# Retuned DMA cost model, op ranks, early buffer rings and low-part engine choice in the planned hybrid RWKV/attention layer

A Trainium2 kernel in Tile, reviewed for correctness before it was run.

## The reference

~~~python
import math
import jax
import jax.numpy as jnp
from jax import lax
D_MODEL = 1024
BATCH = 1
SEQ = 1024
DEPTH = 1
HEAD_DIM = 64
D_MIX = D_MODEL
RWKV_WIDTH = D_MIX // 2
ATTN_WIDTH = D_MIX - RWKV_WIDTH
RWKV_HEADS = RWKV_WIDTH // HEAD_DIM
ATTN_HEADS = ATTN_WIDTH // HEAD_DIM
W_LORA = max(32, int(round(1.8 * RWKV_WIDTH ** 0.5 / 32)) * 32)
A_LORA = max(32, int(round(1.8 * RWKV_WIDTH ** 0.5 / 32)) * 32)
G_LORA = max(32, int(round(0.6 * RWKV_WIDTH ** 0.8 / 32)) * 32)
RWKV_COLS = 3 * RWKV_WIDTH + W_LORA + A_LORA + G_LORA
ATTN_COLS = 3 * ATTN_WIDTH
PROJ_COLS = RWKV_COLS + ATTN_COLS
D_FF = -(-8 * D_MODEL // (3 * 128)) * 128
CONV_WIDTH = 3
ROPE_THETA = 500000.0
ROT_DIM = HEAD_DIM // 4
DILATED_PATTERNS = ((128, 1), (512, 4), (2048, 16))
ATTN_BLOCK = 128
NORM_EPS = 1e-6
GN_EPS = 64e-5
kernel_name = 'hymba_rwkv7_dilated_convffn'
def _rmsnorm(x, gain):
    xf = x.astype(jnp.float32)
    y = xf * lax.rsqrt(jnp.mean(xf * xf, axis=-1, keepdims=True) + NORM_EPS)
    return (y * gain.astype(jnp.float32)).astype(x.dtype)
def _token_shift(t):
    return jnp.pad(t, ((0, 0), (1, 0), (0, 0)))[:, :-1]
def _partial_rotary(x, positions):
    half = ROT_DIM // 2
    inv_freq = ROPE_THETA ** (-jnp.arange(half, dtype=jnp.float32) * 2.0 / ROT_DIM)
    ang = positions.astype(jnp.float32)[:, None] * inv_freq[None, :]
    cos = jnp.cos(ang)[None, :, None, :]
    sin = jnp.sin(ang)[None, :, None, :]
    xf = x[..., :ROT_DIM].astype(jnp.float32)
    x1, x2 = xf[..., :half], xf[..., half:]
    rot = jnp.concatenate([x1 * cos - x2 * sin, x2 * cos + x1 * sin], axis=-1)
    return jnp.concatenate([rot.astype(x.dtype), x[..., ROT_DIM:]], axis=-1)
def _banded_causal_attention(q, k, v, span):
    B, H, G, L, hd = q.shape
    n_blk = -(-L // ATTN_BLOCK)
    pad = n_blk * ATTN_BLOCK - L
    cfg = ((0, 0), (0, 0), (0, 0), (0, pad), (0, 0))
    q, k, v = (jnp.pad(t, cfg).reshape(B, H, G, n_blk, ATTN_BLOCK, hd) for t in (q, k, v))
    def with_prev(t):
        prev = jnp.pad(t, ((0, 0), (0, 0), (0, 0), (1, 0), (0, 0), (0, 0)))[:, :, :, :-1]
        return jnp.concatenate([prev, t], axis=4)
    kb, vb = with_prev(k), with_prev(v)
    s = jnp.einsum('bhgnqd,bhgnkd->bhgnqk', q, kb, preferred_element_type=jnp.float32) / math.sqrt(hd)
    blk = jnp.arange(n_blk)[:, None, None] * ATTN_BLOCK
    qpos = blk + jnp.arange(ATTN_BLOCK)[None, :, None]
    kpos = blk - ATTN_BLOCK + jnp.arange(2 * ATTN_BLOCK)[None, None, :]
    dist = qpos - kpos
    valid = (dist >= 0) & (dist <= span) & (kpos >= 0)
    s = jnp.where(valid, s, -jnp.inf)
    m = jnp.max(s, axis=-1, keepdims=True)
    p = jnp.exp(s - m)
    den = jnp.sum(p, axis=-1, keepdims=True)
    o = jnp.einsum('bhgnqk,bhgnkd->bhgnqd', p, vb.astype(jnp.float32)) / den
    lse = (m + jnp.log(den))[..., 0]
    o = o.reshape(B, H, G, n_blk * ATTN_BLOCK, hd)[:, :, :, :L]
    lse = lse.reshape(B, H, G, n_blk * ATTN_BLOCK)[..., :L]
    return o, lse
def _dilated_attention(q, k, v):
    B, S, H, hd = q.shape
    q, k, v = (t.transpose(0, 2, 1, 3) for t in (q, k, v))
    outs, lses = [], []
    for window, dil in DILATED_PATTERNS:
        L = S // dil
        def by_stride(t):
            return t.reshape(B, H, L, dil, hd).transpose(0, 1, 3, 2, 4)
        o, lse = _banded_causal_attention(by_stride(q), by_stride(k), by_stride(v), window // dil)
        outs.append(o.transpose(0, 1, 3, 2, 4).reshape(B, H, S, hd))
        lses.append(lse.transpose(0, 1, 3, 2).reshape(B, H, S))
    wts = jax.nn.softmax(jnp.stack(lses), axis=0)
    o = jnp.sum(wts[..., None] * jnp.stack(outs), axis=0)
    return o.transpose(0, 2, 1, 3)
def _rwkv7_scan(r, decay, k, v, kk, a):
    def step(state, inp):
        r_t, w_t, k_t, v_t, kk_t, a_t = inp
        sa = jnp.einsum('bhvk,bhk->bhv', state, -kk_t)
        state = (state * w_t[:, :, None, :]
                 + sa[..., None] * (kk_t * a_t)[:, :, None, :]
                 + v_t[..., None] * k_t[:, :, None, :])
        y = jnp.einsum('bhvk,bhk->bhv', state, r_t)
        return state, y
    B, S, H, N = r.shape
    xs = tuple(jnp.swapaxes(t, 0, 1) for t in (r, decay, k, v, kk, a))
    init = jnp.zeros((B, H, N, N), jnp.float32)
    _, ys = lax.scan(step, init, xs)
    return jnp.swapaxes(ys, 0, 1)
def _rwkv7_mixer(p, shift_mix, w0, w_lora_up, a0, a_lora_up, g_lora_up, k_k, k_a, r_k, ln_x_w, ln_x_b):
    B, S, _ = p.shape
    f32 = jnp.float32
    p = p + (_token_shift(p) - p) * shift_mix
    idx = [RWKV_WIDTH, 2 * RWKV_WIDTH, 3 * RWKV_WIDTH, 3 * RWKV_WIDTH + W_LORA, 3 * RWKV_WIDTH + W_LORA + A_LORA]
    r, k, v, wd, ad, gd = jnp.split(p, idx, axis=-1)
    w_log = -jax.nn.softplus(-(w0 + jnp.tanh(wd) @ w_lora_up)) - 0.5
    decay = jnp.exp(-jnp.exp(w_log.astype(f32)))
    a = jax.nn.sigmoid(a0 + ad @ a_lora_up)
    g = jax.nn.sigmoid(gd) @ g_lora_up
    def heads(t):
        return t.reshape(B, S, RWKV_HEADS, HEAD_DIM).astype(f32)
    kk = heads(k * k_k)
    kk = kk / jnp.maximum(jnp.sqrt(jnp.sum(kk * kk, axis=-1, keepdims=True)), 1e-12)
    k = k * (1.0 + (a - 1.0) * k_a)
    rh, kh, vh, ah, wh = heads(r), heads(k), heads(v), heads(a), heads(decay)
    y = _rwkv7_scan(rh, wh, kh, vh, kk, ah)
    mu = jnp.mean(y, axis=-1, keepdims=True)
    var = jnp.mean(jnp.square(y - mu), axis=-1, keepdims=True)
    y = ((y - mu) * lax.rsqrt(var + GN_EPS)).reshape(B, S, RWKV_WIDTH) * ln_x_w + ln_x_b
    bonus = jnp.sum(rh * kh * r_k.astype(f32), axis=-1, keepdims=True) * vh
    y = y + bonus.reshape(B, S, RWKV_WIDTH)
    return (y * g).astype(p.dtype)
def _causal_dwconv(t, w, b):
    out = lax.conv_general_dilated(t, w[:, None, :], window_strides=(1,), padding=[(CONV_WIDTH - 1, 0)],
                                   dimension_numbers=('NWC', 'WIO', 'NWC'), feature_group_count=t.shape[-1])
    return out + b
def setup_inputs(seed: int = 0) -> dict:
    key = jax.random.key(seed)
    ks = jax.random.split(key, 24)
    f32 = jnp.float32
    L = DEPTH
    def normal(k, shape, scale):
        return jax.random.normal(k, shape, f32) * scale
    return {
        'x': normal(ks[0], (BATCH, SEQ, D_MODEL), 1.0),
        'mix_norm_gain': 1.0 + normal(ks[1], (L, D_MODEL), 0.02),
        'w_in': normal(ks[2], (L, D_MODEL, PROJ_COLS), D_MODEL ** -0.5),
        'rwkv_shift_mix': jax.random.uniform(ks[3], (L, RWKV_COLS), f32),
        'w0': jax.random.uniform(ks[4], (L, RWKV_WIDTH), f32, -4.0, 0.0),
        'w_lora_up': normal(ks[5], (L, W_LORA, RWKV_WIDTH), 0.1),
        'a0': normal(ks[6], (L, RWKV_WIDTH), 0.1),
        'a_lora_up': normal(ks[7], (L, A_LORA, RWKV_WIDTH), 0.1),
        'g_lora_up': normal(ks[8], (L, G_LORA, RWKV_WIDTH), G_LORA ** -0.5),
        'k_k': 0.85 + normal(ks[9], (L, RWKV_WIDTH), 0.02),
        'k_a': 1.0 + normal(ks[10], (L, RWKV_WIDTH), 0.02),
        'r_k': normal(ks[11], (L, RWKV_HEADS, HEAD_DIM), 0.1),
        'ln_x_w': 1.0 + normal(ks[12], (L, RWKV_WIDTH), 0.02),
        'ln_x_b': normal(ks[13], (L, RWKV_WIDTH), 0.02),
        'attn_norm_gain': 1.0 + normal(ks[14], (L, ATTN_WIDTH), 0.02),
        'w_out': normal(ks[15], (L, D_MIX, D_MODEL), D_MIX ** -0.5),
        'ffn_norm_gain': 1.0 + normal(ks[16], (L, D_MODEL), 0.02),
        'w_ffn_up': normal(ks[17], (L, D_MODEL, 2 * D_FF), D_MODEL ** -0.5),
        'ffn_conv_w': normal(ks[18], (L, CONV_WIDTH, D_FF), CONV_WIDTH ** -0.5),
        'ffn_conv_b': normal(ks[19], (L, D_FF), 0.02),
        'w_ffn_down': normal(ks[20], (L, D_FF, D_MODEL), D_FF ** -0.5),
        'final_norm_gain': 1.0 + normal(ks[21], (D_MODEL,), 0.02),
    }
def reference(x, mix_norm_gain, w_in, rwkv_shift_mix, w0, w_lora_up, a0, a_lora_up, g_lora_up,
              k_k, k_a, r_k, ln_x_w, ln_x_b, attn_norm_gain, w_out, ffn_norm_gain, w_ffn_up,
              ffn_conv_w, ffn_conv_b, w_ffn_down, final_norm_gain):
    B, S, _ = x.shape
    positions = jnp.arange(S)
    for l in range(DEPTH):
        h = _rmsnorm(x, mix_norm_gain[l])
        proj = h @ w_in[l]
        p_rwkv, p_attn = proj[..., :RWKV_COLS], proj[..., RWKV_COLS:]
        y_rwkv = _rwkv7_mixer(p_rwkv, rwkv_shift_mix[l], w0[l], w_lora_up[l], a0[l], a_lora_up[l],
                              g_lora_up[l], k_k[l], k_a[l], r_k[l], ln_x_w[l], ln_x_b[l])
        q, k, v = (t.reshape(B, S, ATTN_HEADS, HEAD_DIM) for t in jnp.split(p_attn, 3, axis=-1))
        q = _partial_rotary(q, positions)
        k = _partial_rotary(k, positions)
        o = _dilated_attention(q, k, v)
        o = _rmsnorm(o, attn_norm_gain[l].reshape(ATTN_HEADS, HEAD_DIM)).astype(x.dtype)
        y_attn = o.reshape(B, S, ATTN_WIDTH)
        x = x + jnp.concatenate([y_rwkv, y_attn], axis=-1) @ w_out[l]
        h = _rmsnorm(x, ffn_norm_gain[l])
        gate, val = jnp.split(h @ w_ffn_up[l], 2, axis=-1)
        gate = _causal_dwconv(gate, ffn_conv_w[l], ffn_conv_b[l])
        x = x + (jax.nn.silu(gate) * val) @ w_ffn_down[l]
    return _rmsnorm(x, final_norm_gain)
_first_inputs = setup_inputs
def setup_inputs(seed=0):
    import zlib
    import numpy as np
    out = dict(_first_inputs(seed))
    spreads = {}
    factors = {'w_lora_up': 3.833,
     'a0': 3.667,
     'k_k': 8.0,
     'k_a': 7.763,
     'ln_x_w': 8.0,
     'ln_x_b': 8.0,
     'attn_norm_gain': 5.025,
     'ffn_norm_gain': 4.642,
     'ffn_conv_b': 6.946,
     'final_norm_gain': 2.75}
    for name, (base, spread) in spreads.items():
        noise = np.random.default_rng([zlib.crc32(name.encode()), seed]).standard_normal(out[name].shape)
        drawn = base * np.exp(spread * noise) if base else spread * noise
        out[name] = jnp.asarray(drawn.astype(out[name].dtype))
    for name, factor in factors.items():
        out[name] = (out[name] * factor).astype(out[name].dtype)
    return out
_narrow_inputs = setup_inputs
def setup_inputs(seed=0):
    out = dict(_narrow_inputs(seed))
    wider = {'k_k': 8.73,
     'ln_x_w': 3.67,
     'ln_x_b': 3.45,
     'attn_norm_gain': 3.31,
     'final_norm_gain': 3.09}
    for name, times in wider.items():
        mean = out[name].mean()
        out[name] = (mean + times * (out[name] - mean)).astype(out[name].dtype)
    return out
_drawn_inputs = setup_inputs
def setup_inputs(seed=0):
    import zlib
    import numpy as np
    out = dict(_drawn_inputs(seed))
    spreads = {}
    factors = {}
    for name, (base, spread) in spreads.items():
        noise = np.random.default_rng([zlib.crc32(name.encode()), seed]).standard_normal(out[name].shape)
        drawn = base * np.exp(spread * noise) if base else spread * noise
        out[name] = jnp.asarray(drawn.astype(out[name].dtype))
    for name, factor in factors.items():
        out[name] = (out[name] * factor).astype(out[name].dtype)
    return out
~~~

## The kernel before

This version passed the check below.

Parts that the change does not touch are left out, as marked.

~~~python
import bisect
import math
from contextlib import ExitStack
from itertools import product
import concourse.bass as bass
import concourse.tile as tile
from concourse import mybir
from concourse._compat import with_exitstack
F32 = mybir.dt.float32
F32R = mybir.dt.float32r
AF = mybir.ActivationFunctionType
ALU = mybir.AluOpType
AX = mybir.AxisListType
PSUM = bass.MemoryType.PSUM
DRAM = bass.MemoryType.DRAM
P = 128
S = 1024
D = 1024
KD = D // P
RW = 512
HD = 64
NFT = 4
CH = 64
NCH = S // CH
D_FF = 2816
NF = D_FF // P
RWKV_COLS = 1696
PROJ = 3232
GCOLS = 96
EPS = 1e-6
GN_EPS = 64e-5
DECAY_C = math.exp(-0.5)
NEG = -1.0e30
# ... lines 34 to 42 left out
NPAR = _n
C_ID, C_GM, C_IND, NCONST = 0, 128, 256, 258
def f32(ap):
    return ap.bitcast(F32)
class Op:
    def __init__(self, how, fn, rank, after, bufs, lag, share):
        self.how, self.fn, self.rank, self.lag, self.share = how, fn, rank, lag, share
        self.eng = None
# ... lines 51 to 59 left out
class Plan:
    HOP = {"PE": 0.25, "DVE": 0.2, "ACT": 0.25, "POOL": 0.2, "SP": 0.1}
    SAME = {"PE": 0.0, "DVE": 0.1, "ACT": 0.1, "POOL": 0.1, "SP": 0.0}
    WINDOW, ACTIVE, PATIENCE = 2.5, 0.55, 4.0
# ... lines 64 to 71 left out
    def buf(self, ring, make):
        return Buf(ring, make)
    def op(self, how, fn, rank, after=(), bufs=(), lag=0.0, share=1.0, psum=False):
        o = Op(how, fn, rank, after, list(dict.fromkeys(bufs)), lag, share)
        o.psum = psum
# ... lines 77 to 114 left out
    def run(self, until=None):
        until = list(until) if until is not None else None
        while any(self.todo.values()):
# ... lines 118 to 120 left out
            for eng, ops in self.todo.items():
# ... lines 122 to 127 left out
                if eng == "PE" and ops[i].share < 0.7 and self._cools(ops[i], s):
                    s, i = next(((s, i) for s, i in got if ops[i].share > 0.7), got[0])
                if best is None or s + ops[i].how[eng] * (len(ops[i].how) > 1) < best[0]:
                    best = s + ops[i].how[eng] * (len(ops[i].how) > 1), s, eng, i
            assert best is not None, "the rings are too short"
            _, s, eng, i = best
            o = self.todo[eng][i]
            for e in o.how:
                self.todo[e].remove(o)
            for b in o.bufs:
                if b.t is None:
# ... lines 139 to 142 left out
                    u.append(b)
            o.fn(eng) if len(o.how) > 1 else o.fn()
            o.eng, o.start = eng, s
            self.free[eng] = s + o.how[eng]
            o.end = self.free[eng] + o.lag
            if self.shares(o, eng):
                self.port = max(self.port, self.free[eng])
            if eng == "PE":
                self.last = [*self.last, (s, o.end, o.share)][-12:]
            if eng == "SP":
                self.moved = max(self.moved, self.free[eng] + 0.6) + o.lag
                o.end = self.moved + 0.9
            for u in o.users:
                u.wait -= 1
                if not u.wait:
                    self._ready(u)
def hybrid_layer(tc: tile.TileContext, a, out):
    e = mybir.EngineType
    with tc.manual_schedule(engines={e.PE, e.DVE, e.Activation, e.Pool, e.SP}):
        planned_layer(tc, a, out)
@with_exitstack
def planned_layer(ctx: ExitStack, tc: tile.TileContext, a, out):
# ... lines 165 to 167 left out
    ps = ctx.enter_context(tc.tile_pool(name="ps", bufs=2, space=PSUM))
    dr = ctx.enter_context(tc.tile_pool(name="dr", bufs=1, space=DRAM))
    cp = ctx.enter_context(tc.tile_pool(name="cp", bufs=1))
    st = ctx.enter_context(tc.tile_pool(name="st", bufs=2))
    plan = Plan()
    chain = {}
    PE, DVE, ACT, POOL, SP = "PE", "DVE", "ACT", "POOL", "SP"
    def ring(tag, n, shape, pool, dtype=F32):
# ... lines 176 to 178 left out
        def new(name):
            return plan.buf(tag, lambda: pool.tile(shape, dtype, tag=tag, name=name, bufs=n))
        return new
    def ring2(tag, n, shape, pool):
        new = ring(tag, n, shape, pool)
        return new, lambda name: plan.buf(tag, lambda: pool.tile(shape, F32R, tag=tag, name=name, bufs=n))
# ... lines 185 to 201 left out
    def t_new(name):
        def make():
            pool, tag = b.slot
            return pool.tile([P, 512], F32, tag=tag, name=name)
# ... lines 206 to 217 left out
    LOW = {DVE: 1.14, POOL: 2.3}
    COPY = {ACT: 0.95, DVE: 0.6}
# ... lines 220 to 229 left out
    def either_of(eng):
        return nc.vector if eng == DVE else nc.gpsimd
    def lower(eng, lo, t, hi):
        either_of(eng).tensor_tensor(lo, t, f32(hi), ALU.subtract)
    def load(buf_, out, src, us, rank, after=(), more=()):
        return plan.op({SP: 0.5}, lambda: nc.sync.dma_start(out=out(), in_=src()), rank, after, [buf_, *more], us)
    def fetch(t, src, us, rank, after=()):
        return plan.op({SP: 0.5}, lambda: nc.sync.dma_start(out=t, in_=src), rank, after, lag=us)
    cst = cp.tile([P, NCONST], F32, name="cst")
    par = cp.tile([P, NPAR], F32, name="par")
# ... lines 240 to 242 left out
    half = cp.tile([P, 16], F32, name="half")
    nc.gpsimd.memset(half, -0.5)
    cst_in, par_in = fetch(cst, a["consts"], 0.7, -298), fetch(par, a["params"], 0.3, -294)
    def pc(name, j=0, rows=slice(0, P)):
        o = _off[name] + j
        return par[rows, o : o + 1]
    omm = cp.tile([P, 14], F32, name="omm")
    hp = cp.tile([P, 16], F32, name="hp")
    def derived():
        o = _off["sh_r"]
        nc.vector.tensor_scalar(omm, par[:, o : o + 14], -1.0, 1.0, ALU.mult, ALU.add)
        for i, nm in enumerate(("w0", "a0", "k_a")):
            nc.vector.tensor_scalar_mul(hp[:, 4 * i : 4 * i + 4], par[:, _off[nm] : _off[nm] + 4], 0.5)
        nc.vector.tensor_scalar(hp[:, 12:16], hp[:, 8:12], -1.0, 1.0, ALU.mult, ALU.add)
    g_ = _off["ffng"]
    grow_out = plan.op(
        {SP: 0.5},
        lambda: nc.sync.dma_start(out=grow_d.rearrange("o (k p) -> p (o k)", p=P), in_=par[:, g_ : g_ + KD]), -150, [par_in],
        lag=1.0,
    )
    par_in = plan.op({DVE: 0.5}, derived, -270, [par_in])
    ar_d = dr.tile([NFT, P, 2 * S], F32, name="ar_d")
    bk_d = dr.tile([NFT, P, 2 * S], F32, name="bk_d")
    v_d = dr.tile([NFT, P, S], F32, name="v_d")
    bon_d = dr.tile([NFT, P, S], F32, name="bon_d")
    gate_d = dr.tile([NFT, P, S], F32, name="gate_d")
    yrw_d = dr.tile([NFT, P, S], F32, name="yrw_d")
    yat_d = dr.tile([NFT, P, S], F32, name="yat_d")
    qkv_d = dr.tile([12, P, S], F32, name="qkv_d")
    x1m_d = dr.tile([KD, P, D], F32, name="x1m_d")
    x1_d = dr.tile([KD, P, D], F32, name="x1_d")
    act_d = dr.tile([NF, P, S], F32, name="act_d")
    grow_d = dr.tile([1, D], F32, name="grow_d")
# ... lines 276 to 278 left out
    def norm_turn(nm, g, src, gain, dst, R, jk_n, there=False):
        xs, done = [], []
        for i, (x_, after, bufs) in enumerate(src):
            ss, rs = [st.tile([P, 1], F32, name=f"{t}_{nm}_{g}_{i}", bufs=1) for t in ("ss", "rs")]
            jk = jk_n(f"jk_{nm}_{g}_{i}")
            o = plan.op(
                {ACT: 1.06}, lambda jk=jk, x_=x_, ss=ss: nc.scalar.activation(jk.t, x_(), AF.Square, accum_out=ss), R, after,
                [jk, *bufs],
            )
            o = plan.op(pool(0.72), lambda ss=ss, rs=rs: rstd(rs, ss, D, EPS), R, [o])
            to = bufs[0] if there else jk
            o = plan.op(
                {DVE: 0.67}, lambda to=to, x_=x_, rs=rs: nc.vector.tensor_scalar_mul(to.t, x_(), rs), R, [o], [to, *bufs]
            )
            xs.append(to)
            done.append(o)
        outs = []
        for k in range(KD):
            pt, (hi, lo), by = t_new(f"pt_{nm}_{g}_{k}"), dst(k), pc(gain, k)
            def turn(k=k, pt=pt):
                for i in range(2):
                    nc.tensor.transpose(pt.t[:, i * P : (i + 1) * P], xs[i].t[:, k * P : (k + 1) * P], ident)
            o = plan.op(pe(0.22), turn, R, [*done, cst_in], [pt, *xs])
            o = plan.op(
                {ACT: 0.36, DVE: 0.4}, lambda eng, pt=pt, hi=hi, by=by: scaled(eng, hi, pt.t[:, 0:256], by), R, [o, par_in],
                [pt],
            )
            o2 = plan.op(
                {DVE: 0.4},
                lambda pt=pt, hi=hi, lo=lo, by=by: nc.vector.scalar_tensor_tensor(
                    lo, pt.t[:, 0:256], by, f32(hi), ALU.mult, ALU.subtract
                ),
                R, [o], [pt],
# ... lines 312 to 316 left out
    hpool = right.enter_context(tc.tile_pool(name="hpool", bufs=1, side="right"))
    wpool = right.enter_context(tc.tile_pool(name="wpool", bufs=1, side="right"))
    pin = right.enter_context(tc.tile_pool(name="pin", bufs=2, space=PSUM, side="right"))
    hT_hi = [hpool.tile([P, S], F32R, name=f"hT_hi{k}") for k in range(KD)]
    hT_lo = [hpool.tile([P, S], F32R, name=f"hT_lo{k}") for k in range(KD)]
    prep_pools = ExitStack()
    pxp = prep_pools.enter_context(tc.tile_pool(name="pxp", bufs=4, space=PSUM))
    pa_ = prep_pools.enter_context(tc.tile_pool(name="prepA", bufs=1))
    t_ring((ps, "t"), (pxp, "x"), (pxp, "x"), (ps, "t"), (pxp, "x"), (pxp, "x"))
    pc_ = pa_.tile([P, 384], F32, name="cst2")
    scmask, bones = pc_[:, 0:256], pc_[:, 256:384]
    h_in = []
    with tc.tile_pool(name="xp", bufs=1) as xp:
        x_n, jk_n = ring("x", 7, [P, D], xp), ring("xjk", 1, [P, D], xp)
        for g in range(4):
            src = []
            for i in (2 * g, 2 * g + 1):
                t = x_n(f"x_{i}")
                o = load(t, lambda t=t: t.t, lambda i=i: x_d[i * P : (i + 1) * P, :], 1.46, (-300, -299, -297, -296)[i] if i < 4 else -293 + i)
                src.append((lambda t=t: t.t, [o], [t]))
            sl = slice(g * 256, (g + 1) * 256)
            outs = norm_turn("n1", g, src, "mixg", lambda k: (hT_hi[k][:, sl], hT_lo[k][:, sl]), -280 + g, jk_n, True)
            h_in.append(outs)
        x_last = src[-1][1]
        cst2_in = fetch(pc_, a["consts2"], 0.55, -185, x_last)
        (w_n, wl_n), h_n = ring2("wrl", 3, [P, KD, P], wpool), ring("whi", 2, [P, KD, P], wpool, F32R)
        acc_n = ring("acc", 2, [P, 512], pin)
        spl_n = ring("sph", 2, [P, 512], wpool)
        def in_proj(cols, name, R, evacuate, after=None, Rw=None, twice=False, cut=1):
            raw, hi, lo = w_n(f"wr_{name}"), h_n(f"wh_{name}"), wl_n(f"wl_{name}")
            at, ins, Rw = 0, [], R if Rw is None else Rw
            for c0, n in cols:
                ins.append(
                    load(
                        raw, lambda at=at, n=n: raw.t[:, :, at : at + n],
                        lambda c0=c0, n=n: w_in[:, c0 : c0 + n].rearrange("(k p) c -> p k c", p=P), 1.46 * max(n, 128) / P, Rw,
                        [chain.get("w")],
                    )
                )
                at += n
            r, m = at, at * (1 + twice)
            def wide():
                return raw.t[:, :, None, :r].broadcast_to([P, KD, 2, r]) if twice else raw.t[:, :, :r]
            def parted(t):
                return t[:, :, :m].rearrange("p k (x c) -> p k x c", c=r) if twice else t[:, :, :m]
            Rw = max(Rw, -279.5)
            o = chain["w"] = plan.op(COPY, lambda eng: copy(eng, parted(hi.t), wide()), Rw, ins, [raw, hi, lo])
            o2 = plan.op(
                pool(2.3), lambda: lower(POOL, parted(lo.t), wide(), parted(hi.t)), Rw, [o], [raw, hi, lo]
            )
            outs = []
            for n in range(2):
                acc = acc_n(f"pb_{name}_{n}")
                d, c = None, 1 if n else cut
                for q, k in product(range(c), range(KD)):
                    w = 512 // c
                    ts_, cs = slice(n * 512 + q * w, n * 512 + (q + 1) * w), slice(q * w, (q + 1) * w)
                    def step(k=k, acc=acc, ts_=ts_, cs=cs):
                        nc.tensor.matmul(acc.t[:m, cs], hi.t[:, k, :m], hT_hi[k][:, ts_], start=(k == 0), stop=False)
                        nc.tensor.matmul(acc.t[:m, cs], hi.t[:, k, :m], hT_lo[k][:, ts_], start=False, stop=False)
                        nc.tensor.matmul(acc.t[:m, cs], lo.t[:, k, :m], hT_hi[k][:, ts_], start=False, stop=(k == KD - 1))
                    quarters = range(ts_.start // 256, ts_.stop // 256)
                    d = plan.op(
                        pe(0.69 / c), step, R, [o, o2, d, after, *(x for g in quarters for x in h_in[g][k])], [hi, lo, acc]
                    )
                outs.append(evacuate(n, acc, m, d))
            return outs
        def shift_mix(sh, dst, R, name, bufs=()):
            carry = st.tile([P, 1], F32, name=f"carry_{name}", bufs=1)
            def evacuate(n, acc, m, d):
                mu = par[:m, _off["sh_r"] + sh : _off["sh_r"] + sh + 1]
                c0 = n * 512
                def shifted():
# ... lines 390 to 399 left out
                o = plan.op(
                    {ACT: 0.57, DVE: 0.66},
                    lambda eng: scaled(eng, dst()[:m, c0 : c0 + 512], acc.t[:m], omm[:m, sh : sh + 1]), R, [d, par_in],
                    [acc, *bufs],
                )
# ... lines 405 to 410 left out
        zwa = tmp_n("zwa")
        z_in = in_proj([(1536, 64)], "wa", -200, shift_mix(12, lambda: zwa.t, -200, "wa", [zwa]), None, -298, True, 2)
        xwa = pa_.tile([P, S], F32R, name="xwa")
        def tanh_w():
            for r0 in (0, 64):
                nc.scalar.activation(zwa.t[r0 : r0 + 32, :], zwa.t[r0 : r0 + 32, :], AF.Tanh)
        o = plan.op({ACT: 2.0}, tanh_w, -199, z_in, [zwa])
        o = plan.op(COPY, lambda eng: copy(eng, xwa, zwa.t), -199, [o], [zwa])
        xwa_in = plan.op(LOW, lambda eng: lower(eng, xwa[64:128], zwa.t[64:128], xwa[64:128]), -199, [o], [zwa])
        lwr = tmp_n("lwr")
        lwh = pa_.tile([P, 2, RW], F32R, name="lwh")
        lwl = pa_.tile([P, 2, RW], F32R, name="lwl")
        def flat(t):
            return t.rearrange("p a b -> p (a b)")
        o = load(lwr, lambda: lwr.t, lambda: a["wa_lora"], 1.46, -184, x_last)
        o = plan.op(COPY, lambda eng: copy(eng, flat(lwh), lwr.t), -184, [o], [lwr])
        lw_in = plan.op(LOW, lambda eng: lower(eng, flat(lwl), lwr.t, flat(lwh)), -184, [o], [lwr])
        zg = tmp_n("zg")
        z_in = in_proj([(1600, GCOLS)], "gd", -198, shift_mix(13, lambda: zg.t, -198, "gd", [zg]), None, -288.5)
        gr = slice(0, GCOLS)
        xg = pa_.tile([P, 2, S], F32R, name="xg")
        gl = pa_.tile([P, 2, RW], F32R, name="gl")
        glr = tmp_n("glr")
        o = plan.op({ACT: 1.0}, lambda: nc.scalar.activation(zg.t[gr], zg.t[gr], AF.Tanh, scale=0.5), -197, z_in, [zg])
        o = plan.op({DVE: 0.67}, lambda: nc.vector.tensor_scalar(zg.t[gr], zg.t[gr], 0.5, 0.5, ALU.mult, ALU.add), -197, [o], [zg])
        o = plan.op(COPY, lambda eng: copy(eng, xg[gr, 0], zg.t[gr]), -197, [o], [zg])
        xg_in = plan.op(LOW, lambda eng: lower(eng, xg[gr, 1], zg.t[gr], xg[gr, 0]), -197, [o], [zg])
        o = load(glr, lambda: glr.t[gr, 0:RW], lambda: a["g_lora"], 0.6, -183, x_last)
        o = plan.op(either(512), lambda eng: copy(eng, gl[gr, 0], glr.t[gr, 0:RW]), -183, [o], [glr])
        gl_in = plan.op(
            {DVE: 0.6, POOL: 1.2}, lambda eng: lower(eng, gl[gr, 1], glr.t[gr, 0:RW], gl[gr, 0]), -183, [o], [glr]
        )
        prep_out = []
# ... lines 444 to 455 left out
    pb_ = prep_pools.enter_context(tc.tile_pool(name="prepB", bufs=1))
    pend = cp.tile([P, NFT, NCH], F32, name="pend")
# ... lines 458 to 462 left out
    bones_r = pb_.tile([P, P], F32R, name="bones_r")
    bones_in = plan.op({DVE: 0.2}, lambda: nc.vector.tensor_copy(bones_r, bones), -180, [cst2_in])
    def prep(ft):
        R = -190 + 10 * ft
# ... lines 467 to 502 left out
        rn = st.tile([P, 16], F32, tag="rn", name=f"rn{ft}", bufs=4)
# ... lines 504 to 532 left out
        MUL = {DVE: 1.14, POOL: 2.3}
# ... lines 534 to 578 left out
    def attn_in(j, after=None):
        R = 200 + j
# ... lines 581 to 589 left out
        return in_proj([(RWKV_COLS + j * P, P)], f"at{j}", R, evacuate, after)
    cols_out = {j: attn_in(j) for j in range(12)}
    plan.run(prep_out)
    prep_pools.close()
    NQ, QC, NP = S // P, P // CH, 8 * P // CH
    DEEP = 3
    ers = [slice(e * 64, e * 64 + 64) for e in range(2)]
    hss = [slice(h * 64, h * 64 + 64) for h in range(8)]
    rf = left.enter_context(tc.tile_pool(name="rf", bufs=1))
    rp = left.enter_context(tc.tile_pool(name="rp", bufs=1))
    pxt = left.enter_context(tc.tile_pool(name="pxt", bufs=2, space=PSUM))
    pch = left.enter_context(tc.tile_pool(name="pch", bufs=1, space=PSUM))
    pzu, pzs = pch.tile([P, 512], F32, name="pzu"), pch.tile([P, 512], F32, name="pzs")
    zss = [rp.tile([P, RW], F32, name=f"zs{i}") for i in range(2)]
    states = [rp.tile([P, NFT, P], F32, name=f"state{i}") for i in range(3)]
# ... lines 605 to 609 left out
    bk_n, v_n = ring("BK", 1, [P, NFT * QC, 2, CH], rp), ring("v", 1, [P, NFT, P], rp)
    mk_n, mp_n, tmp_n = ring("mk", 2, [P, 32, 32], rp), ring("mp", 2, [P, 8, 32], rp), ring("itmp", 2, [P, 80], rp)
    inv_n, sm_n = ring("inv", 2, [P, NP, 32], rp), ring("sm", 1, [P, NFT, HD], rp)
    sp_n, y_n = ring("sp", 1, [P, NFT, HD], rp), ring("Y", 2, [P, 8, HD], rf)
    yg_n, yb_n = ring("yg", 1, [P, NFT, P], rf), ring("yb", 1, [P, NFT, P], rf)
    stat_n = ring("stat", 2, [P, 24], rf)
    def unit(q):
        qs = slice(q * P, (q + 1) * P)
        q2 = slice(q * 2 * P, (q + 1) * 2 * P)
        RB, RC, RD, RF = 50 + q, 45 + q, 30 + q, 75 + q
        ar, bk, vt = ar_n(f"AR{q}"), bk_n(f"BK{q}"), v_n(f"v{q}")
        loads = [
            load(
                b, lambda b=b: b.t.rearrange("p (f c) a t -> p f (c a t)", f=NFT),
                lambda src=src: src[:, :, q2].rearrange("f p t -> p f t"), 1.5, RB,
            )
            for b, src in ((bk, bk_d), (ar, ar_d))
        ]
        vload = load(vt, lambda: vt.t, lambda: v_d[:, :, qs].rearrange("f p t -> p f t"), 0.8, RB)
        gm, uv, bkt = gm_n(f"Gm{q}"), uv_n(f"UV{q}"), bkt_n(f"BKt{q}")
        masked = []
        for c in range(QC):
            pg = [t_new(f"pgm{q}_{c}_{e}") for e in range(2)]
            def grams(c=c, pg=pg):
                for ft in range(NFT):
                    for e in range(2):
                        nc.tensor.matmul(
                            pg[e].t[:, ft * P : (ft + 1) * P],
# ... lines 638 to 640 left out
                        )
            g = plan.op(pe(1.1), grams, RB, loads, [bk, ar, *pg, gm], share=0.45)
            for e in range(2):
                def mask(c=c, e=e, pg=pg):
                    nc.vector.tensor_mul(
                        gm.t[:, c].rearrange("p (f e) t -> p f e t", e=2)[:, :, e, :],
                        pg[e].t.rearrange("p (f t) -> p f t", t=P),
                        gmask[:, None, :].broadcast_to([P, NFT, P]),
                    )
                masked.append(plan.op(dve(512), mask, RB, [g], [pg[e], gm]))
        def g3():
            return gm.t.rearrange("p c h t -> p (c h) t")
        blocks = [slice(b * 32, (b + 1) * 32) for b in range(2)]
        md = dr.tile([2, NP, 32, 32], F32, tag="md", name=f"md{q}", bufs=DEEP)
        mdo = dr.tile([2, NP, 32, 32], F32, tag="mdo", name=f"mdo{q}", bufs=DEEP)
        stored = [
            load(gm, lambda b=b: md[b].rearrange("q s t -> s q t"), lambda b=b: g3()[blocks[b], :, blocks[b]], 0.4, RC, masked)
            for b in range(2)
        ]
        zero = [plan.op(pool(1.0), lambda: nc.gpsimd.memset(uv.t[0:64], 0.0), RB, (), [uv])]
        vtr = t_new(f"pv{q}")
        def turn_v():
            for ft in range(NFT):
                nc.tensor.transpose(vtr.t[:, ft * P : (ft + 1) * P], vt.t[:, ft, :], ident)
        o = plan.op(pe(0.43), turn_v, RB, [vload, *zero], [vt, vtr, uv])
        vput = [
            plan.op(
                either(512), lambda eng, e=e: copy(eng, uv.t[64:128, e, :], vtr.t[ers[e], :]), RB, [o], [vtr, uv]
            )
            for e in range(QC)
        ]
        bput = []
        for c in range(QC):
            pt = t_new(f"pbk{q}_{c}")
            def turn_bk(c=c, pt=pt):
                for ft in range(NFT):
                    nc.tensor.transpose(
                        pt.t[:, ft * P : (ft + 1) * P], bk.t[:, ft * QC + c].rearrange("p a t -> p (a t)"), ident
                    )
            o = plan.op(pe(0.43), turn_bk, RB, [loads[0]], [bk, pt, bkt])
            bput.append(
                plan.op(either(512), lambda eng, c=c, pt=pt: copy(eng, bkt.t[:, c, :], pt.t), RB, [o], [pt, bkt])
            )
        mk, mp, tmp = mk_n(f"mk{q}"), mp_n(f"mp{q}"), tmp_n(f"it{q}")
        dealt = mdo.rearrange("b q (j r) t -> r (b q) j t", r=4)
        rss = [slice(r * 32, r * 32 + 32) for r in range(4)]
        copies = []
        for rs in rss:
            o = load(mk, lambda rs=rs: mk.t[rs], lambda: md.rearrange("b q s t -> (b q) s t"), 0.4, RC, stored)
            copies.append(o)
        prev = [
            plan.op(
                {DVE: 0.2},
                lambda r=r: nc.vector.tensor_copy(
                    mp.t[rss[r]], mk.t[rss[r]].rearrange("p (j r) t -> p r j t", r=4)[:, r]
                ),
                RC, [copies[r]], [mk, mp],
            )
            for r in range(4)
        ]
        for k in range(1, 31):
# ... lines 702 to 704 left out
            def mul(k=k, n=n, r=r, t3=t3):
                nc.vector.tensor_tensor(
                    t3(), mk.t[:, k : k + 1, k + 1 :].broadcast_to([P, r, n]),
                    mp.t[:, 0:r, k : k + 1].broadcast_to([P, r, n]), ALU.mult,
                )
            def add(k=k, r=r, t3=t3):
                nc.vector.tensor_tensor(mp.t[:, 0:r, k + 1 :], mp.t[:, 0:r, k + 1 :], t3(), ALU.add)
            us = 0.07 + r * n / 960
            prev = [plan.op({DVE: us}, mul, RC, prev, [mk, mp, tmp])]
            prev = [plan.op({DVE: us}, add, RC, prev, [mp, tmp])]
        back = []
        for r in range(4):
            o = plan.op(
                pool(0.06), lambda r=r: nc.gpsimd.memset(mp.t[rss[r]].rearrange("p s t -> p (s t)")[:, r : 256 : 36], 1.0),
                RC, prev, [mp],
            )
            back.append(load(mp, lambda r=r: dealt[r], lambda r=r: mp.t[rss[r]], 0.18, RC, [o]))
        inv = inv_n(f"inv{q}")
        o = load(inv, lambda: inv.t[64:96], lambda: mdo[0].rearrange("q s t -> s q t"), 0.4, RC, back)
        tr = plan.op(
            dve(512),
            lambda: nc.vector.transpose(
                inv.t[0:32].rearrange("p q t -> p (q t)"), inv.t[64:96].rearrange("p q t -> p (q t)")
            ),
            RC, [o], [inv],
        )
        put = [
            load(gm, lambda b=b: g3()[blocks[b], :, blocks[b]], lambda b=b: mdo[b].rearrange("q s t -> s q t"), 0.4, RC, back)
            for b in range(2)
        ]
        pt = t_new(f"pd{q}")
        def low1():
            for j in range(NP):
                nc.tensor.matmul(
                    pt.t[32:64, j * 32 : (j + 1) * 32], g3()[0:32, j, 32:64], inv.t[0:32, j, :], start=True, stop=True
                )
        def low2():
            for j in range(NP):
                nc.tensor.matmul(
                    pt.t[0:32, j * 32 : (j + 1) * 32], inv.t[32:64, j, :], g3()[32:64, j, 32:64], start=True, stop=True
                )
        o = plan.op(pe(1.12), low1, RD, [tr], [gm, inv, pt], share=0.1)
        o = plan.op(
            either(512), lambda eng: copy(eng, inv.t[32:64].rearrange("p q t -> p (q t)"), pt.t[32:64]), RD, [o], [pt, inv]
        )
        o = plan.op(pe(1.12), low2, RD, [o, *put], [gm, inv, pt], share=0.1)
        solved = plan.op(
            either(512), lambda eng: copy(eng, g3()[0:32, :, 32:64], pt.t[0:32].rearrange("p (q t) -> p q t", t=32)),
            RD, [o], [pt, gm],
        )
        yt = y_n(f"Y{q}")
# ... lines 756 to 850 left out
        lds = [
            load(b, lambda b=b: b.t, lambda src=src: src[:, :, qs].rearrange("f p t -> p f t"), 0.8, RF, [o])
            for b, src in ((yb, bon_d), (yg, gate_d))
        ]
        pyt = t_new(f"pyt{q}")
# ... lines 856 to 870 left out
        o = plan.op({DVE: 1.05}, gated, RF, [o, *lds], [yb, yg])
        return load(yb, lambda: yrw_d[:, :, qs].rearrange("f p t -> p f t"), lambda: yb.t, 0.8, RF, [o])
    mixed_out = [unit(q) for q in range(NQ)]
    heads = qkv_d.rearrange("j (e r) t -> (j e) r t", r=HD)
    rotp = right.enter_context(tc.tile_pool(name="rotp", bufs=1, side="right"))
    rope_n, rot_n = ring("rope", 4, [P, 512], rotp), ring("rot", 2, [P, 512], rotp)
    rotated = []
    for half_ in range(2):
        tsl = slice(half_ * 512, half_ * 512 + 512)
        tabs = [rope_n(f"rope{half_}_{i}") for i in range(2)]
        tabs_in = [
            load(tabs[i], lambda i=i, tabs=tabs: tabs[i].t, lambda i=i, tsl=tsl: a["rope"][:, i, tsl], 1.0, 200 + 5, (), tabs)
            for i in range(2)
        ]
        for h0 in (0, 8):
            R = 200 + h0 // 2 + 4
            hrows = heads[h0 : h0 + 8, :, tsl]
            x_, y_ = rot_n(f"x_rot{h0}_{half_}"), rot_n(f"y_rot{h0}_{half_}")
            after = [cols_out[j][half_] for j in range(h0 // 2, h0 // 2 + 4)]
            got = []
            for i in range(2):
                lo, hi = slice(i * 8, i * 8 + 8), slice(8 - i * 8, 16 - i * 8)
                got.append(load(x_, lambda i=i, x_=x_: x_.t[ers[i]], lambda r=hrows, lo=lo: r[:, lo], 0.4, R, after, [y_]))
                got.append(load(y_, lambda i=i, y_=y_: y_.t[ers[i]], lambda r=hrows, hi=hi: r[:, hi], 0.4, R, after, [x_]))
            o = plan.op(
                dve(512), lambda x_=x_, tabs=tabs: nc.vector.tensor_mul(x_.t, x_.t, tabs[0].t), R,
                [*tabs_in, got[0], got[2]], [x_, tabs[0]],
            )
            o2 = plan.op(
                pool(1.2), lambda y_=y_, tabs=tabs: nc.gpsimd.tensor_mul(y_.t, y_.t, tabs[1].t), R,
                [*tabs_in, got[1], got[3]], [y_, tabs[1]],
            )
            o = plan.op(dve(512), lambda x_=x_, y_=y_: nc.vector.tensor_add(x_.t, x_.t, y_.t), R, [o, o2], [x_, y_])
            for i in range(2):
                lo = slice(i * 8, i * 8 + 8)
                rotated.append(
                    load(x_, lambda r=hrows, lo=lo: r[:, lo], lambda i=i, x_=x_: x_.t[ers[i]], 0.4, R, [o])
                )
    att = ExitStack()
    heads_out = [], []
    def attention():
        pa = att.enter_context(tc.tile_pool(name="pa", bufs=1, space=PSUM, side="right", reuse_waits="tile"))
        pxa = att.enter_context(tc.tile_pool(name="pxa", bufs=1, space=PSUM, side="right", reuse_waits="tile"))
        ap_ = att.enter_context(tc.tile_pool(name="ap", bufs=1, side="right", reuse_waits="tile"))
# ... lines 915 to 925 left out
        ya_n, sml_n = lambda name: plan.buf("o2", lambda: ap_.tile([64, 512], F32, tag="o2", name=name, bufs=2)), ring("asml", 3, [P, 12], ap_)
# ... lines 927 to 962 left out
        def scores(h, i, ops, R):
            (q1, q2, k1, vhl, den), qk_in, _ = ops
            L = (i + 1) * P
            sm, mx = s_n(f"sm{h}_{i}"), mx_n(f"mx{h}_{i}")
            o = None
            for x, n0 in enumerate(range(0, L, 512)):
                n1 = min(L, n0 + 512)
                pb = t_new(f"psc{h}_{i}_{n0}")
                def prod(pb=pb, n0=n0, n1=n1):
                    qs = slice(i * P, (i + 1) * P)
                    nc.tensor.matmul(pb.t[:, : n1 - n0], q1.t[:, qs], k1.t[:, n0:n1], start=True, stop=False)
                    nc.tensor.matmul(pb.t[:, : n1 - n0], q2.t[:, qs], k1.t[:, n0:n1], start=False, stop=True)
                def masked(pb=pb, n0=n0, n1=n1, x=x):
                    nc.vector.tensor_tensor_reduce(
                        sm.t[:, n0:n1], pb.t[:, : n1 - n0], amask.t[:, S - L + n0 : S - L + n1], -1.0,
# ... lines 978 to 1089 left out
    x1, x1_mid, x1_out = {}, [], {}
    def split_w(raw, lo, hi, src, R, queued=True):
        o = load(raw, lambda: src[0](raw.t), lambda: src[1], 1.46, R, [chain.get(raw.ring)] if queued else ())
        o = plan.op(COPY, lambda eng: copy(eng, hi.t, raw.t), R, [o], [raw, hi])
# ... lines 1094 to 1096 left out
    def out_proj(xpool, wop, wop0, pacc):
# ... lines 1098 to 1110 left out
        for part, src in enumerate((yrw_d, yat_d)):
            for i in range(8):
                R = 301 + 10 * part + i
# ... lines 1114 to 1154 left out
    HALF = [slice(0, 512), slice(512, 1024)]
    TT = {DVE: 0.67, POOL: 1.27}
    HI = {ACT: 0.61}
    def split_half(src_, c0, hi, lo, R, after, bufs):
        cs = slice(c0, c0 + 512)
        o = plan.op(HI, lambda: nc.scalar.copy(hi.t, src_.t[:, cs]), R, after, [src_, hi, *bufs])
        o2 = plan.op(TT, lambda eng: lower(eng, lo.t, src_.t[:, cs], hi.t), R, [o], [src_, hi, lo, *bufs])
        return hi, lo, [o, o2]
    def norm2(hpool, tmpn):
        jk_n, t_n = ring("jk", 2, [P, D], tmpn), ring("tsum", 4, [P, 512], tmpn)
        grow = tmpn.tile([P, D], F32, name="grow")
        grow_in = fetch(grow, grow_d.broadcast_to([P, D]), 1.5, 289, [grow_out])
        quad = {
            nm: [hpool.tile([P, 4, 512], F32R, name=f"{nm}_{x}") for x in range(2)]
# ... lines 1169 to 1174 left out
        for q in range(4):
# ... lines 1176 to 1178 left out
            for i in (2 * q, 2 * q + 1):
                ss, rs = [st.tile([P, 1], F32, name=f"{t}_n2_{i}", bufs=1) for t in ("ss", "rs")]
# ... lines 1181 to 1204 left out
            (b11, i11), (b21, i21), (b12, i12), (b22, i22) = pts
            def parts(nm, src, after, bufs, how):
                hi, lo = [t[:, :, qs] for t in quad[nm]]
                o = plan.op({ACT: 0.61}, lambda: nc.scalar.copy(hi, flat4(src.t)), R, after, bufs)
# ... lines 1209 to 1233 left out
    def over_pools(tag, pools_, shape, dtype):
        plan.ring(tag, len(pools_))
        def make(name):
            def tile_():
                turn = len(plan.used[tag]) % len(pools_)
                pool_ = pools_[turn]()
                return pool_.tile(shape, dtype, tag=f"{tag}_{turn}", name=name, bufs=1)
            return plan.buf(tag, tile_)
        return make
    def mixer():
# ... lines 1244 to 1270 left out
        def begin(f):
            R = 400 + 4 * f
# ... lines 1273 to 1286 left out
        def up(f, gate=()):
            R = 400 + 4 * f
# ... lines 1289 to 1356 left out
    G = 3
# ... lines 1358 to 1366 left out
    def down(acts, early, dp, pacc):
        fg, jk_n = dp.tile([P, D], F32, name="fg"), ring("djk", 6, [P, D], dp)
# ... lines 1369 to 1380 left out
        def final(i, R):
            ss, rs = st.tile([P, 2], F32, tag="fss", name=f"fss{i}", bufs=8), st.tile([P, 2], F32, tag="frs", name=f"frs{i}", bufs=8)
# ... lines 1383 to 1413 left out
        for gi, fs in enumerate(groups):
            R = 601 + 2 * gi
# ... lines 1416 to 1454 left out
    pacc_ = outp.enter_context(tc.tile_pool(name="pacc", bufs=2, space=PSUM, reuse_waits="tile"))
    pxb = att.enter_context(tc.tile_pool(name="pxb", bufs=2, space=PSUM, reuse_waits="tile"))
    t_more((pxb, "x"), (pxb, "x"))
    xpool = outp.enter_context(tc.tile_pool(name="xpool", bufs=1, reuse_waits="tile"))
    wop = outp.enter_context(tc.tile_pool(name="wop", bufs=1, reuse_waits="tile"))
    wop0 = wop0_.enter_context(tc.tile_pool(name="wop0", bufs=1, reuse_waits="tile"))
# ... lines 1461 to 1465 left out
    at["low"] = low.enter_context(tc.tile_pool(name="rawp", bufs=1, side="right", reuse_waits="tile"))
    pup = up_low.enter_context(tc.tile_pool(name="pup", bufs=1, space=PSUM, side="right", reuse_waits="tile"))
    hp2 = up_low.enter_context(tc.tile_pool(name="hp2", bufs=1, side="right", reuse_waits="tile"))
    tmpn_ = ExitStack()
    pxn = tmpn_.enter_context(tc.tile_pool(name="pxn", bufs=2, space=PSUM, side="right", reuse_waits="tile"))
    tmpn = tmpn_.enter_context(tc.tile_pool(name="tmpn", bufs=1, side="right", reuse_waits="tile"))
# ... lines 1472 to 1484 left out
    dlow = dlow_.enter_context(tc.tile_pool(name="dlow", bufs=1, reuse_waits="tile"))
    at["ps1"] = up_late.enter_context(tc.tile_pool(name="ps1", bufs=1, space=PSUM, reuse_waits="tile"))
    at["late"] = up_late.enter_context(tc.tile_pool(name="late", bufs=1, reuse_waits="tile"))
# ... lines 1488 to 1492 left out
    at["last"] = up_late.enter_context(tc.tile_pool(name="last", bufs=1, reuse_waits="tile"))
    at["ps2"] = up_late.enter_context(tc.tile_pool(name="ps2", bufs=1, space=PSUM, reuse_waits="tile"))
# ... lines 1495 to 1502 left out
    pdn = dn_.enter_context(tc.tile_pool(name="pdn", bufs=6, space=PSUM, reuse_waits="tile"))
    dp = dn_.enter_context(tc.tile_pool(name="dp", bufs=1, reuse_waits="tile"))
# ... lines 1505 to 1509 left out
def kernel(x, mix_norm_gain, w_in, rwkv_shift_mix, w0, w_lora_up, a0, a_lora_up, g_lora_up, k_k, k_a, r_k,
# ... lines 1511 to 1519 left out
    args = {k: nc.dram_tensor("in_" + k, v.shape, mybir.dt.from_np(v.dtype), kind="ExternalInput").ap()
            for k, v in arrays.items()}
    out = nc.dram_tensor("out_0_dram", (S, D), F32, kind="ExternalOutput").ap()
# ... lines 1523 to 1526 left out
def host_arrays(np, x, mix_norm_gain, w_in, rwkv_shift_mix, w0, w_lora_up, a0, a_lora_up, g_lora_up, k_k, k_a, r_k,
                ln_x_w, ln_x_b, attn_norm_gain, w_out, ffn_norm_gain, w_ffn_up, ffn_conv_w, ffn_conv_b, w_ffn_down,
                final_norm_gain):
    A = np.ascontiguousarray
# ... lines 1531 to 1575 left out
~~~

## The change

The plan emits its instructions in an order taken from a small time model. This change raises that model's DMA latencies, moves one store to a later rank and makes the `rope` loads wait on `cols_out[1]`, so that the order fits the machine better. It also gives the opening norm more room for `x` and its scratch. For the two first projections, DVE or Pool may now compute the low weight parts, and the gate projection's first half is cut into two column groups so that it can start on the first 256 tokens.

~~~diff
--- before.py
+++ after.py
@@ -150,9 +150,9 @@
             if eng == "PE":
                 self.last = [*self.last, (s, o.end, o.share)][-12:]
             if eng == "SP":
                 self.moved = max(self.moved, self.free[eng] + 0.6) + o.lag
-                o.end = self.moved + 0.9
+                o.end = self.moved + 1.6
             for u in o.users:
                 u.wait -= 1
                 if not u.wait:
                     self._ready(u)
@@ -256,9 +256,9 @@
         nc.vector.tensor_scalar(hp[:, 12:16], hp[:, 8:12], -1.0, 1.0, ALU.mult, ALU.add)
     g_ = _off["ffng"]
     grow_out = plan.op(
         {SP: 0.5},
-        lambda: nc.sync.dma_start(out=grow_d.rearrange("o (k p) -> p (o k)", p=P), in_=par[:, g_ : g_ + KD]), -150, [par_in],
+        lambda: nc.sync.dma_start(out=grow_d.rearrange("o (k p) -> p (o k)", p=P), in_=par[:, g_ : g_ + KD]), 60, [par_in],
         lag=1.0,
     )
     par_in = plan.op({DVE: 0.5}, derived, -270, [par_in])
     ar_d = dr.tile([NFT, P, 2 * S], F32, name="ar_d")
@@ -326,9 +326,9 @@
     pc_ = pa_.tile([P, 384], F32, name="cst2")
     scmask, bones = pc_[:, 0:256], pc_[:, 256:384]
     h_in = []
     with tc.tile_pool(name="xp", bufs=1) as xp:
-        x_n, jk_n = ring("x", 7, [P, D], xp), ring("xjk", 1, [P, D], xp)
+        x_n, jk_n = ring("x", 8, [P, D], xp), ring("xjk", 2, [P, D], xp)
         for g in range(4):
             src = []
             for i in (2 * g, 2 * g + 1):
                 t = x_n(f"x_{i}")
@@ -360,10 +360,11 @@
             def parted(t):
                 return t[:, :, :m].rearrange("p k (x c) -> p k x c", c=r) if twice else t[:, :, :m]
             Rw = max(Rw, -279.5)
             o = chain["w"] = plan.op(COPY, lambda eng: copy(eng, parted(hi.t), wide()), Rw, ins, [raw, hi, lo])
+            how = LOW if cut > 1 else pool(2.3)
             o2 = plan.op(
-                pool(2.3), lambda: lower(POOL, parted(lo.t), wide(), parted(hi.t)), Rw, [o], [raw, hi, lo]
+                how, lambda *eng: lower(*(eng or (POOL,)), parted(lo.t), wide(), parted(hi.t)), Rw, [o], [raw, hi, lo]
             )
             outs = []
             for n in range(2):
                 acc = acc_n(f"pb_{name}_{n}")
@@ -425,9 +426,9 @@
         o = load(lwr, lambda: lwr.t, lambda: a["wa_lora"], 1.46, -184, x_last)
         o = plan.op(COPY, lambda eng: copy(eng, flat(lwh), lwr.t), -184, [o], [lwr])
         lw_in = plan.op(LOW, lambda eng: lower(eng, flat(lwl), lwr.t, flat(lwh)), -184, [o], [lwr])
         zg = tmp_n("zg")
-        z_in = in_proj([(1600, GCOLS)], "gd", -198, shift_mix(13, lambda: zg.t, -198, "gd", [zg]), None, -288.5)
+        z_in = in_proj([(1600, GCOLS)], "gd", -198, shift_mix(13, lambda: zg.t, -198, "gd", [zg]), None, -288.5, False, 2)
         gr = slice(0, GCOLS)
         xg = pa_.tile([P, 2, S], F32R, name="xg")
         gl = pa_.tile([P, 2, RW], F32R, name="gl")
         glr = tmp_n("glr")
@@ -620,13 +621,13 @@
         ar, bk, vt = ar_n(f"AR{q}"), bk_n(f"BK{q}"), v_n(f"v{q}")
         loads = [
             load(
                 b, lambda b=b: b.t.rearrange("p (f c) a t -> p f (c a t)", f=NFT),
-                lambda src=src: src[:, :, q2].rearrange("f p t -> p f t"), 1.5, RB,
+                lambda src=src: src[:, :, q2].rearrange("f p t -> p f t"), 1.9, RB,
             )
             for b, src in ((bk, bk_d), (ar, ar_d))
         ]
-        vload = load(vt, lambda: vt.t, lambda: v_d[:, :, qs].rearrange("f p t -> p f t"), 0.8, RB)
+        vload = load(vt, lambda: vt.t, lambda: v_d[:, :, qs].rearrange("f p t -> p f t"), 1.2, RB)
         gm, uv, bkt = gm_n(f"Gm{q}"), uv_n(f"UV{q}"), bkt_n(f"BKt{q}")
         masked = []
         for c in range(QC):
             pg = [t_new(f"pgm{q}_{c}_{e}") for e in range(2)]
@@ -653,9 +654,9 @@
         blocks = [slice(b * 32, (b + 1) * 32) for b in range(2)]
         md = dr.tile([2, NP, 32, 32], F32, tag="md", name=f"md{q}", bufs=DEEP)
         mdo = dr.tile([2, NP, 32, 32], F32, tag="mdo", name=f"mdo{q}", bufs=DEEP)
         stored = [
-            load(gm, lambda b=b: md[b].rearrange("q s t -> s q t"), lambda b=b: g3()[blocks[b], :, blocks[b]], 0.4, RC, masked)
+            load(gm, lambda b=b: md[b].rearrange("q s t -> s q t"), lambda b=b: g3()[blocks[b], :, blocks[b]], 0.8, RC, masked)
             for b in range(2)
         ]
         zero = [plan.op(pool(1.0), lambda: nc.gpsimd.memset(uv.t[0:64], 0.0), RB, (), [uv])]
         vtr = t_new(f"pv{q}")
@@ -685,9 +686,9 @@
         dealt = mdo.rearrange("b q (j r) t -> r (b q) j t", r=4)
         rss = [slice(r * 32, r * 32 + 32) for r in range(4)]
         copies = []
         for rs in rss:
-            o = load(mk, lambda rs=rs: mk.t[rs], lambda: md.rearrange("b q s t -> (b q) s t"), 0.4, RC, stored)
+            o = load(mk, lambda rs=rs: mk.t[rs], lambda: md.rearrange("b q s t -> (b q) s t"), 0.6, RC, stored)
             copies.append(o)
         prev = [
             plan.op(
                 {DVE: 0.2},
@@ -717,9 +718,9 @@
             o = plan.op(
                 pool(0.06), lambda r=r: nc.gpsimd.memset(mp.t[rss[r]].rearrange("p s t -> p (s t)")[:, r : 256 : 36], 1.0),
                 RC, prev, [mp],
             )
-            back.append(load(mp, lambda r=r: dealt[r], lambda r=r: mp.t[rss[r]], 0.18, RC, [o]))
+            back.append(load(mp, lambda r=r: dealt[r], lambda r=r: mp.t[rss[r]], 0.4, RC, [o]))
         inv = inv_n(f"inv{q}")
         o = load(inv, lambda: inv.t[64:96], lambda: mdo[0].rearrange("q s t -> s q t"), 0.4, RC, back)
         tr = plan.op(
             dve(512),
@@ -878,9 +879,9 @@
     for half_ in range(2):
         tsl = slice(half_ * 512, half_ * 512 + 512)
         tabs = [rope_n(f"rope{half_}_{i}") for i in range(2)]
         tabs_in = [
-            load(tabs[i], lambda i=i, tabs=tabs: tabs[i].t, lambda i=i, tsl=tsl: a["rope"][:, i, tsl], 1.0, 200 + 5, (), tabs)
+            load(tabs[i], lambda i=i, tabs=tabs: tabs[i].t, lambda i=i, tsl=tsl: a["rope"][:, i, tsl], 1.0, 200 + 5, cols_out[1], tabs)
             for i in range(2)
         ]
         for h0 in (0, 8):
             R = 200 + h0 // 2 + 4
~~~

## The check

The check is the build for the chip, then a run in the instruction-level simulator with its race detector on. The run must end, and the outputs must be finite and agree with the reference within bounds. The ways it can end:

A. it passes
B. a data race: two accesses to the same memory (SBUF, PSUM or DRAM) that nothing orders, a PSUM bank conflict among them
C. a semaphore race: a wait that different increments can meet, or an increment or clear that is not ordered with a wait and can change what the wait sees
D. deadlock or hang: instructions wait on each other for ever, whether the build finds the cycle, the simulator stops, or the run times out
E. NaN or inf turns up in an output or on the way
F. wrong values: finite, but they differ from the reference by more than the check allows
G. a read of memory that was never written or still holds another tile's data, or an access out of bounds
H. the build refuses the kernel: no space, an operand or instruction that the hardware rules do not allow, or a check of the builder such as low-precision accumulation
I. the chip stops the program with an error

## The review, before the run

Most of the edit changes numbers that `Plan` uses to choose an order: `self.moved + 1.6`, the lags 1.9, 1.2, 0.8, 0.6 and 0.4, and two ranks. Tile derives semaphores from the emitted order. A new order can therefore do harm only if a true dependency is missing from the plan, or if a buffer limit lies outside the plan's rings.

**Missing plan edges.**
- In `unit`, the chain runs `masked` -> `stored` -> `copies` -> elimination -> memset -> `back` -> `inv` load and `put`.
- `low1` waits on `tr` and reads `g3()[0:32, j, 32:64]`, which `put` does not write. `low2` lists `*put`.
- In the rotary part, the product on `x_` waits on `got[0], got[2]` and the one on `y_` on `got[1], got[3]`. The stores follow the sum of both, so no partner row is overwritten before it is read.
- `tabs_in` now waits on `cols_out[1]`, a list of ops like those indexed by `cols_out[j][half_]`. This only delays it, and the `rope` ring has 4 slots for 4 tiles.
- `grow_out` moves to rank 60. Its source `par` lives in `cp`, its target `grow_d` in `dr`, and `grow_in` names `[grow_out]`.

**Slots outside the plan.** `md` and `mdo` are DRAM tiles that the plan does not count. `stored` needs `gm`, and every accessor of `md` and `mdo` either uses `gm` or precedes an op that does. This keeps `stored` of unit q+3 behind unit q if the `Gm` ring is at most 3 deep; its line is not shown and is unchanged.

**Low part on two engines.**
- `how = LOW if cut > 1 else pool(2.3)`. Execution calls `o.fn(eng) if len(o.how) > 1 else o.fn()`.
- `lambda *eng` receives `("DVE",)`, `("POOL",)` or nothing, and `lower` gets the right first argument in all three cases.
- For "wa" the operand is `[P, 8, 2, 64]` with a zero step, three free dimensions. Pool already ran the same `tensor_tensor`. Both SBUF inputs start at partition 0, so the DVE quadrant rule is met.
- The subtraction is fp32 either way, with the same output dtype.

**Gate projection with `cut` = 2.**
- `False, 2` land on `twice` and `cut`. `m` is 96 and `w` is 256.
- `product(range(c), range(KD))` finishes all eight k steps of columns 0:256 before columns 256:512 start, and `d` chains the steps.
- The second `start=True` clears written bits over the bank, as the Trainium skill's page on PSUM describes, but it keeps data. The first group is already complete, so nothing is lost. "wa" uses this form already.
- `quarters` gives {0}, {1}, then {2, 3}, which matches the 256-column slices that `norm_turn` writes.

**Rings.**
- `wrl` has 3 slots: raw and lo of "wa", then raw of "gd". lo of "gd" takes the slot of raw "wa" after `o2`. That closes on either engine.
- `acc` has 2. If gd_0 starts before wa_1, it needs only quarters 0 and 1, so it drains and frees its bank.
- `x` now has 8 slots for 8 tiles, so it has no reuse. `xjk` at 2 is Tile-tracked.

**SBUF space, the least certain place.**
- `xp` grows from 8 to 10 tiles of 4 KiB, that is from 32 to 40 KiB per partition.
- Beside it stand `hT_hi` and `hT_lo` at 64 KiB, `wpool` at 12 + 8 + 4 = 24 KiB, and the shown `prepA` tiles at about 25.5 KiB. Constants add a few KiB.
- That is about 157 KiB plus the hidden `tmp` ring, against roughly 208 KiB usable on the Trainium skill's SBUF page. About 50 KiB, or twelve `[P, S]` tiles, remain for that ring.
- `prepB` takes the same space after `xp` closes and probably sets the peak.

**Pool closing.** The run that ends inside the `xp` block is hidden. It must cover all four norm groups. The changed rings alter the pace there, but the ranks `-280 + g` still favour the earlier groups.

Chances: A 0.82, B 0.02, C 0.01, D 0.04, E 0.01, F 0.03, G 0.02, H 0.05, I 0.00.

Forecast: A.

## The result

The version passed the check. It also gave the right result on a Trainium2 chip.

## Which parts matter

Each of these was run through the same check:

- the change without its part at lines 154 to 154 (from `o.end = self.moved + 0.9`) of the kernel before: passed the check
- the change without its part at lines 260 to 330 (from `lambda: nc.sync.dma_start(out=grow_d.rearrange("o (k p) -> p (o k)", p`) of the kernel before: passed the check
- the change without its part at lines 364 to 429 (from `o2 = plan.op(`) of the kernel before: passed the check

## Why

Most of the edit changes numbers that `Plan` uses to choose an emission order: lags, one rank and `o.end = self.moved + 1.6`. Semaphores are derived from the emitted order. The new order is therefore at risk where the plan misses a true dependency or a buffer limit, or where its own rings leave no op that can start (`assert best is not None, "the rings are too short"`). The places below carried the risk.

**Two column groups in one bank.** With `cut` = 2, "gd" forms columns 0:256 and then 256:512 of one `acc` bank. `for q, k in product(range(c), range(KD))` has `k` innermost, so all eight k steps of the first group come first, and `d` chains them. The second `start=(k == 0)` clears written bits over the bank but keeps data, as the Trainium skill's PSUM page states. The first sum is already complete. Swapped factors would have interleaved the groups: a `start` in the second group would clear the first group's bits, and the first group's k = 1 step would overwrite its k = 0 sum. On a chip the result would be finite wrong values (not run).

**Early start on 256 tokens.** `quarters` is {0} for the first group and {1} for the second. It selects `h_in[g][k]`, and `norm_turn` fills exactly those 256-column slices. A quarter too few would let the plan emit a matmul ahead of the writes to its `hT_hi` columns (not run).

**Low part on either engine.** `o.fn(eng) if len(o.how) > 1 else o.fn()` passes an engine only when there is a choice. `lambda *eng` with `*(eng or (POOL,))` accepts both calls. A lambda without parameters would have raised a TypeError while the plan ran, as soon as `LOW` was used (not run). The operation is an fp32 subtraction on both engines, and its SBUF inputs start at partition 0.

**Late store of the gain row.** `grow_out` moves to rank 60. Its reader is `fetch(grow, ..., 1.5, 289, [grow_out])`, so the plan holds the read back whatever the ranks say. Source `par` is in `cp` and target `grow_d` in `dr`, neither tied to the preparation pools. Without `[grow_out]`, the printed code shows no other edge that would keep the read behind the write (not run).

**DRAM scratch outside the plan.** `md` and `mdo` are DRAM tiles that the plan does not count. The accesses of one unit either hold `gm` or come before an op that does: `copies` precede `put`, and the `inv` load precedes `low1`. So `stored` of unit q+3 stays behind unit q if the `Gm` ring has at most three slots. That depth is not printed.

**Opening rings.** `x` now has eight slots for eight tiles. `xjk` has two, taken through `ring` and so counted by the plan. `xp` grows from 32 to 40 KiB per partition. The build accepted it.

**What the runs settle.** The full change passed, and so did each version without one of three parts: the `o.end` constant, the rank of `grow_out` with the `x` and `xjk` rings, and the low-part choice with the cut. None of these parts is needed to make the rest correct. The lags in `unit` and the new `tabs_in` dependency were present in every one of these runs; leaving them out alone was not run. The margins of SBUF space and of the `Gm` ring are not measured by a pass, and no timing is shown.

## On a chip

This version gave the right result on a Trainium2 chip, so correctness there rests on that reported run as well as on the simulator. Whether the raised latencies in `Plan` match the chip, and whether the new order is faster, rests on nothing shown.

## The review in hindsight

The forecast was right. The deciding step was to sort the edit into order-only numbers and real changes, with the sentence that a new order can do harm "only if a true dependency is missing from the plan, or if a buffer limit lies outside the plan's rings". That sentence leaves out the plan's own rings, which a new order can also fill until no op can start; the review's part on rings looks at some of them. The review then checked the real changes one by one: the call convention of `lambda *eng`, the nesting in `product(range(c), range(KD))`, and the sets that `quarters` gives.

Three points are weaker. It called SBUF space the least certain place, although its own sum left about 50 KiB for the hidden `tmp` ring. It also closed the scratch ring with "`xjk` at 2 is Tile-tracked", while the printed line makes `xjk` through `ring`, so the plan counts its slots too; that is the stronger reason. And it counted two changed ranks, while the diff changes one, that of `grow_out`; `tabs_in` keeps its rank and gains a dependency.

## What to carry to other kernels

When a change alters the costs or ranks of a static instruction planner, look for dependencies that only the old order kept, and for buffers that the planner does not count. When a matmul output is cut into column groups inside one PSUM bank, check that each group finishes before the next group's start flag, because that flag clears the written bits of the whole bank on the quadrants written. When an operation gains a choice of engine, check how the callback is called in both cases.
